# A change to a kernel

A Trainium2 kernel in Tile. Each change is traced through the code before it is run; then its result is given, and at the end why.

## The inputs

From the reference program:

~~~python
D_MODEL = 1024
BATCH = 1
SEQ = 256
DEPTH = 2
A_HEADS = 4
A_DK = 64
A_DV = 64
B_HEADS = 8
B_GROUPS = 2
B_HPG = B_HEADS // B_GROUPS
B_DH = 64
C_HEADS = 4
C_DH = 64
MIX_WIDTH = A_HEADS * A_DV + B_HEADS * B_DH + C_HEADS * C_DH
D_FF = 4 * D_MODEL
ROPE_THETA = 500000.0
ROT_DIM = B_DH // 4
EPS = 1e-6
NEG_BIG = -1e30
POS_BIG = 1e30
TINY = 1e-30
HGRN_CHUNK = 64
CMP_BLOCK = 32
CMP_STRIDE = 16
CMP_HIDDEN = 128
SEL_BLOCK = 64
SEL_TOPK = 16
WINDOW = 512
NSA_QBLOCK = 64
FOX_QBLOCK = 128
IN_SPLIT = (
    A_HEADS * A_DK, A_HEADS * A_DK, A_HEADS * A_DV, A_HEADS * A_DV,
    B_HEADS * B_DH,
    B_GROUPS * B_DH, B_GROUPS * B_DH,
    B_GROUPS * B_DH, B_GROUPS * B_DH,
    B_GROUPS * B_DH, B_GROUPS * B_DH,
    3 * B_HEADS,
    C_HEADS * C_DH, C_HEADS * C_DH, C_HEADS * C_DH, C_HEADS,
)
IN_WIDTH = sum(IN_SPLIT)
CTX_LEN = 256
GRID_W = 64
HALF = 0.5
D_FF_2 = 2816
N_ADA = 9
CONV_CH = 384
CONV_K = 31
N_HEADS = 8
Q_LORA = 384
KV_LORA = 256
QK_NOPE = 64
def setup_inputs(seed=0):
    out = dict(first_inputs(seed))
    for name, value in second_inputs(seed + 1).items():
        if name != "x":
            out[name + "_2"] = value
    return out
def setup_inputs(seed=0):
    import zlib
    import numpy as np
    out = dict(_drawn_inputs(seed))
    spreads = {}
    factors = {'norm1_g': 2.701,
     'hgrn_lb_logits': 4.128,
     'hgrn_onorm_g': 7.458,
     'nsa_qn_g': 8.0,
     'nsa_kn_g': 8.0,
     'nsa_cmp_pos': 8.0,
     'fox_qn_g': 8.0,
     'fox_kn_g': 8.0,
     'fox_fb': 54.104,
     'ctx_2': 8.0,
     'c_ctx_2': 3.484,
     'b_ada_2': 5.036,
     'g_ffn1_2': 8.0,
     'g_mix_2': 8.0,
     'b_dw_2': 63.257,
     'ln_g_conv_2': 64.0,
     'ln_b_conv_2': 64.0,
     'b_pw_conv_2': 50.68,
     'g_qnorm_2': 8.0,
     'w_uq_2': 4.855,
     'g_kvnorm_2': 8.0,
     'b_fourier_2': 57.067,
     'b_bgate_2': 41.358,
     'g_ffn2_2': 8.0,
     'g_final_2': 7.745}
    for name, (base, spread) in spreads.items():
        noise = np.random.default_rng([zlib.crc32(name.encode()), seed]).standard_normal(out[name].shape)
        drawn = base * np.exp(spread * noise) if base else spread * noise
        out[name] = jnp.asarray(drawn.astype(out[name].dtype))
    for name, factor in factors.items():
        out[name] = (out[name] * factor).astype(out[name].dtype)
    return out
~~~

## The kernel

This version passes the check below. Parts that the changes do not touch are left out, as marked.

~~~python
import numpy as np
import concourse.bass as bass
import concourse.tile as tile
from concourse import mybir
F32 = mybir.dt.float32
F32R = mybir.dt.float32r
BF16 = mybir.dt.bfloat16
U8 = mybir.dt.uint8
U32 = mybir.dt.uint32
I32 = mybir.dt.int32
AF = mybir.ActivationFunctionType
ALU = mybir.AluOpType
AX = mybir.AxisListType
DEPTH = 2
D = 1024
T = 256
# ... lines 17 to 19 left out
CH = 1024
DFF = 4096
DFF2 = 2816
NF2 = DFF2 // 128
NHEAD = 8
CONVC = 384
CK = 31
LAYERS1 = 2
LAYERS2 = 2
AHEAD = 2
NC = 512
NP = 0
# ... lines 32 to 38 stand in the diff
TMI = -9
TAIL = 1
PZ = ((1, 3), (3,))
FP = (2, 5, 7)
AH1 = 1
FOXI = (-1, 1)
HGI = 3
ZP = (1, 2, 3)
NAT = (2, 3)
WARM0 = 12
NJ = 1
MORE1 = ((0, 2), (0, 1))
# ... lines 51 to 56 left out
def _tiles(w, groups):
    k, m = w.shape
    t = w.reshape(k // 128, 128, m // 128, 128)
    parts = []
    for g in groups:
        parts.append(t[:, :, g, :].transpose(1, 0, 2, 3).reshape(128, -1))
    return np.concatenate(parts, axis=1)
def _vec(v):
    return v.reshape(-1, 128).T
OFF1 = np.cumsum([0, 256, 256, 256, 256, 512, 128, 128, 128, 128, 128, 128, 24, 256, 256, 256, 4])
(AQ, AFO, AI, AG, BQ, BKC, BVC, BKS, BVS, BKW, BVW, BG, CQ, CKO, CV, CF) = OFF1[:16]
def _cols1():
    r = lambda a, n: np.arange(a, a + n)
    q = [np.concatenate([r(BQ + j * 64, 64), r(BQ + (4 + j) * 64, 64)]) for j in range(4)]
# ... lines 71 to 73 left out
def _host1(a, out):
    cols = np.concatenate(_cols1())
    r = lambda s, n: np.arange(s, s + n)
    tm2 = np.concatenate([r(BVS, 128), r(BVW, 128), r(BG, 24), r(CF, 4)])
    tm1 = np.concatenate([r(AI, 256), r(CV, 256)])
    rows = np.concatenate([r(0, 256)] + [np.concatenate([r(256 + j * 64, 64), r(512 + j * 64, 64)]) for j in range(4)]
                          + [r(768, 256)])
    for l in range(DEPTH):
        w = a['w_in'][l]
        out[f'w_in{l}'] = _tiles(w[:, cols], W1_GROUPS)
        out[f'w_tm1_{l}'] = w[:, tm1].reshape(8, 128, 512).transpose(1, 0, 2).reshape(128, -1)
        out[f'w_tm2_{l}'] = w[:, tm2].reshape(8, 128, 284).transpose(1, 0, 2).reshape(128, -1)
        wo = a['w_o'][l][rows]
        wo = np.concatenate([wo[k * 128:(k + 1) * 128] for k in WO_K], axis=0)
        out[f'w_o{l}'] = np.concatenate([_tiles(wo[:768], [list(range(8))]), _tiles(wo[768:], [[i] for i in range(8)])], axis=1)
        out[f'w_up{l}'] = _tiles(a['w_up'][l], [[0, 1, 2, 3]] + [[i] for i in range(4, 32)])
        wd = a['w_down'][l]
        out[f'w_dn{l}'] = np.concatenate([_tiles(wd[h * 2048:(h + 1) * 2048], [[i] for i in range(8)]) for h in range(2)], axis=1)
        w1 = a['nsa_cmp_w1'][l].reshape(2, 2, 16, 64, 128)
        out[f'cmp_w1_{l}'] = w1.transpose(1, 3, 0, 2, 4).reshape(128, 2 * 16 * 128)
        out[f'cmp_w2_{l}'] = a['nsa_cmp_w2'][l].transpose(1, 0, 2).reshape(128, 128)
# ... lines 95 to 98 left out
def _layout():
    o = 0
    for n, w in (('n1', 8), ('n2', 8), ('qn', 1), ('kn', 1), ('fqn', 1), ('fkn', 1), ('on', 1), ('fb', 4), ('pos', 64)):
# ... lines 102 to 105 left out
    for n, w in (('gf1', 8), ('gmix', 8), ('gf2', 8), ('bada', 72), ('bdw', 3), ('lng', 3), ('lnb', 3), ('bpw', 8),
                 ('gq', 3), ('gkv', 2), ('bfo', 8), ('bbg', 24), ('wdw', 93)):
# ... lines 108 to 116 left out
def _params(a):
    cols = []
    dup = lambda v: np.concatenate([v, v])[:, None]
    for l in range(DEPTH):
        pos = a['nsa_cmp_pos'][l].reshape(2, 2, 16, 64)
        pos = pos.transpose(3, 1, 0, 2).reshape(64, 64)
        cols += [_vec(a['norm1_g'][l]), _vec(a['norm2_g'][l]), dup(a['nsa_qn_g'][l]), dup(a['nsa_kn_g'][l]),
                 dup(a['fox_qn_g'][l]), dup(a['fox_kn_g'][l]), dup(a['hgrn_onorm_g'][l]),
                 np.broadcast_to(a['fox_fb'][l], (128, 4)), np.concatenate([pos, pos], axis=0)]
    for l in range(DEPTH):
        cols += [_vec(a['g_ffn1_2'][l]), _vec(a['g_mix_2'][l]), _vec(a['g_ffn2_2'][l]), _vec(a['b_ada_2'][l]),
                 _vec(a['b_dw_2'][l]), _vec(a['ln_g_conv_2'][l]), _vec(a['ln_b_conv_2'][l]), _vec(a['b_pw_conv_2'][l]),
                 _vec(a['g_qnorm_2'][l]), _vec(a['g_kvnorm_2'][l]), _vec(a['b_fourier_2'][l]), _vec(a['b_bgate_2'][l]),
                 a['w_dw_2'][l].reshape(CK, 3, 128).transpose(2, 1, 0).reshape(128, 93)]
    lb = a['hgrn_lb_logits'].reshape(2, 2, 128).transpose(2, 0, 1).reshape(128, 4)
    cols += [lb, _vec(a['g_final_2'])]
    return np.concatenate(cols, axis=1)
def _host2(a, out):
    r = lambda s, n: np.arange(s, s + n)
    zero = np.zeros((D, 64), a['w_in_2'].dtype)
    perm = np.concatenate([r(8, 8), r(0, 8), r(24, 8), r(16, 8)])
    for l in range(DEPTH):
        out[f'w_ada{l}'] = a['w_ada_2'][l].T.reshape(72, 128, D).transpose(1, 0, 2).reshape(128, -1)
        for f in (1, 2):
            w1 = a[f'w1_ffn{f}_2'][l].reshape(D, NF2, 1, 128)
            w3 = a[f'w3_ffn{f}_2'][l].reshape(D, NF2, 1, 128)
            w = np.concatenate([w1, w3], axis=2).reshape(D, 2 * DFF2)
            out[f'w13_{f}_{l}'] = _tiles(w, [[0, 1, 2]] + [[i] for i in range(3, 2 * NF2)])
            w2 = a[f'w2_ffn{f}_2'][l]
            out[f'w2_{f}_{l}'] = np.concatenate([_tiles(w2[h * DFF2 // 2:(h + 1) * DFF2 // 2], [[i] for i in range(8)]) for h in range(2)], axis=1)
# ... lines 147 to 149 left out
                w[:, 384:512], w[:, 0:128], w[:, 512:640], w[:, 128:256], w[:, 640:768], w[:, 256:384], w[:, 1440:1952]]
        out[f'w_in2_{l}'] = _tiles(np.concatenate(cols, axis=1), [[0, 1, 2]] + [[i] for i in range(3, 16)])
        uq = a['w_uq_2'][l].reshape(384, 8, 96)
        uq = np.concatenate([uq, uq[:, :, 64 + perm]], axis=2).reshape(384, 1024)
        out[f'w_uq{l}'] = _tiles(uq, [[i] for i in range(8)])
        ukv = a['w_ukv_2'][l].reshape(256, 8, 128)
        uk = ukv[:, :, :64].reshape(256, 512)
        out[f'w_uk{l}'] = _tiles(uk, [[i] for i in range(4)])
        uv = ukv[:, :, 64:].reshape(2, 128, 512)
        out[f'w_uv{l}'] = uv.transpose(1, 0, 2).reshape(128, 1024)
        bg = a['w_bgate_2'][l].reshape(D, 3, 8, 128).transpose(0, 2, 1, 3).reshape(D, 3 * D)
# ... lines 161 to 168 stand in the diff
def _consts():
    f = np.float32
    eye = np.eye(128)
    com = np.concatenate([eye, np.ones((128, 128)),
                          np.concatenate([np.zeros((128, 128)), np.where(np.tril(np.ones((128, 128))) > 0, 0.0, NEG)], axis=1)],
                         axis=1).astype(f)
    half = 8
    inv = np.power(f(500000.0), -np.arange(0, 16, 2, dtype=f) / f(16)).astype(f)
    t = np.arange(T)
    def rope(pos):
        ang = (pos.astype(f)[None, :] * inv[:, None]).astype(f)
        c, s = np.cos(ang.astype(np.float64)), np.sin(ang.astype(np.float64))
        cc = np.ones((64, len(pos)))
        ss = np.zeros((64, len(pos)))
# ... lines 183 to 186 left out
    cend = np.arange(16) * 16 + 31
    c2, s2 = rope(cend)
    perm = np.zeros((128, 128))
# ... lines 190 to 193 left out
    bd = np.zeros((128, 128))
    bd[:64, :64] = bd[64:, 64:] = 1 / 64
    s_, t_ = np.meshgrid(np.arange(128), np.arange(T), indexing='ij')
    tri = (t_ >= s_).astype(f)
    n = np.arange(16)
    valid = (n[None, None, :] < 15) & (cend[None, None, :] <= (np.arange(2)[None, :, None] * 128 + np.arange(128)[:, None, None]))
    cmul = valid.reshape(128, 32).astype(f)
    cadd = np.where(valid, 0.0, NEG).reshape(128, 32)
    oh = np.zeros((128, 4))
    oh[:4] = np.eye(4)
    oh[32:36] = -np.eye(4)
    o, parts = 0, []
    for nm, v in (('c', c1), ('s', s1), ('cc', c2), ('cs', s2), ('perm', perm), ('bd', bd), ('tri', tri),
                  ('cmul', cmul), ('cadd', cadd), ('oh', oh)):
        CB1[nm] = (o, v.shape[1])
        o += v.shape[1]
        parts.append(v.astype(f))
    cb1 = np.concatenate(parts, axis=1)
    mk = []
    for i in range(7):
        b = 1 << i
        s_, t_ = np.meshgrid(np.arange(128), [t for t in range(128) if t & b], indexing='ij')
        mk.append((s_ // (2 * b) == t_ // (2 * b)) & (s_ % (2 * b) < b))
# ... lines 217 to 226 stand in the diff
    ar, ac = row[:, None] * inv, col[:, None] * inv
    ang = np.concatenate([ar, ar, ac, ac], axis=1).astype(np.float64).T
    sg = np.where((np.arange(32) % 16) < 8, -1.0, 1.0)[:, None]
    tab = np.zeros((128, T))
# ... lines 231 to 237 stand in the diff
    cb2 = np.concatenate(parts, axis=1)
    return {'k_com': com, 'k_b1': cb1, 'k_mask': mk, 'k_b2': cb2}
class Stream:
    def __init__(self, k, ap, width=128, per=None):
        self.k, self.ap, self.w = k, ap, width
        self.per = per or CH // width
        self.n = ap.shape[1] // width
        self.i = 0
        self.first = None
    def ahead(self):
        self.first = self.k.load(self.ap[:, :self.per * self.w], self.per * self.w)
        return self
    def next(self):
        i = self.i
        self.i += 1
        c, j = divmod(i, self.per)
        if j == 0:
            n = min(self.per, self.n - i) * self.w
            self.hi, self.lo = self.first or self.k.load(self.ap[:, i * self.w:i * self.w + n], n)
# ... lines 257 to 262 stand in the diff
        P = lambda **kw: ctx.enter_context(tc.tile_pool(**kw))
        self.pc = P(name="consts", bufs=1)
        self.ps_ = P(name="sb", bufs=1)
        self.pp = P(name="psum", bufs=1, space=bass.MemoryType.PSUM)
        self.tabled, self.preload = [], None
        self.loads, self.spare = 0, True
        self.nbuf = NB
        self.pbuf = dict(pa=4, pb=2, po=1, ad=1)
    def U(self, shape, dt=F32, tag='u', name='u'):
        return self.ps_.tile(shape, dt, name=name, tag=tag, bufs=self.nbuf[tag])
    def S(self, w, name='s'):
        return self.ps_.tile([128, w], F32, name=name, tag='ti' if w <= 32 else 'sm', bufs=self.nbuf['ti' if w <= 32 else 'sm'])
    def PS(self, tag, n=512, name='p'):
        t = self.pp.tile([128, 512], F32, name=f"{tag}_{name}", tag=tag, bufs=self.pbuf[tag])
        return t if n == 512 else t[:, :n]
    def load(self, ap, n):
        nc = self.nc
        self.loads += 1
        if self.spare and self.loads % 5 in SPARE:
            raw = self.U([128, 3, 512], F32, 'G', 'wr').rearrange("p a b -> p (a b)")
        else:
            raw = self.U([128, CH], F32, 'wr', 'wr')
        nc.sync.dma_start(raw[:, :n], ap)
# ... lines 286 to 291 stand in the diff
        self.nc.scalar.copy(hi, src)
        self.mark = self.nc.vector.tensor_sub(lo, src, hi)
    def tables(self, name):
        p = self.nc.scalar.preload_act_table_set(name)
        for i in self.tabled:
            self.follow(p, i)
        self.tabled = [p]
        self.preload = p
    def follow(self, later, earlier):
        self.tc.add_manual_dep(later.ins, earlier.ins.name,
                               mybir.DependencyInfo(mybir.DependencyClass.NoSync, mybir.DependencyReason.DATA),
                               reason="order of activation tables")
# ... lines 304 to 308 left out
    def mm(self, o, l, r, start=True, stop=True, skip=False):
        return self.nc.tensor.matmul(o, l, r, start=start, stop=stop, skip_group_check=skip)
    def burst(self, products):
        first = None
        for f in products:
            if first is None:
# ... lines 315 to 320 left out
    def mm3(self, o, wh, wl, ah, al, start, stop, loose=False):
        for i, (w, a) in enumerate(((wh, ah), (wh, al), (wl, ah))):
            s = start and i == 0
            if loose:
                self.mm(o, w, a, s, True, not s)
            else:
                self.mm(o, w, a, s, stop and i == 2)
    def groups(self, ws, outs, kt, act, kouter=False, at=None):
        seen = set()
        if kouter:
            for k in range(kt):
                if at and k == at[0]:
                    at[1]()
                for m, (o, bank) in enumerate(outs):
                    wh, wl = ws.next()
                    self.mm3(o, wh, wl, *act(k), start=k == 0 and bank not in seen, stop=False, loose=True)
                    seen.add(bank)
        else:
            for o, _ in outs:
                for k in range(kt):
                    wh, wl = ws.next()
                    self.mm3(o, wh, wl, *act(k), start=k == 0, stop=k == kt - 1)
    def rstd(self, ms, n, scale, name='r'):
        nc = self.nc
        r, t = self.U([128, n], name=name), self.U([128, n], name='rt')
        self.act(r, ms, AF.Ln, bias=self.eps, scale=scale)
        self.act(r, r, AF.Exp, bias=self.lnh, scale=-0.5)
        self.act(t, r, AF.Square, scale=2.0 * scale ** 0.5)
        nc.vector.scalar_tensor_tensor(t, ms, EPS / scale, t, op0=ALU.add, op1=ALU.mult)
        nc.vector.scalar_tensor_tensor(r, t, 3.0, r, op0=ALU.subtract, op1=ALU.mult, reverse0=True)
# ... lines 351 to 362 left out
    def setup(self):
        nc, a = self.nc, self.a
        T_ = lambda shape, dt, name: self.pc.tile(shape, dt, name=name)
# ... lines 366 to 371 left out
        def ld(what):
# ... lines 373 to 378 left out
            elif what == 'w':
                self.ws = Stream(self, a['w_in0']).ahead()
# ... lines 381 to 400 left out
    def later(self):
        nc, a = self.nc, self.a
        self.cb = self.U([128, a['k_b1'].shape[1]], F32, 'cb', 'cb1')
        nc.sync.dma_start(self.cb, a['k_b1'])
# ... lines 405 to 412 left out
        for i in range(2):
            nc.vector.tensor_scalar(self.hwd[:, i], self.p2(i, 'wdw'), 0.5, None, op0=ALU.mult)
# ... lines 415 to 421 left out
    def p1(self, l, n, i=None):
        o, w = P1[n]
        o += l * P1['_'][1]
        return self.par[:, o:o + w] if i is None else self.par[:, o + i:o + i + 1]
    def p2(self, l, n, i=None):
        o, w = P2[n]
        o += 2 * P1['_'][1] + l * P2['_'][1]
        return self.par[:, o:o + w] if i is None else self.par[:, o + i:o + i + 1]
    def pg(self, n):
# ... lines 431 to 433 left out
    def c1(self, n):
        o, w = CB1[n]
        return self.cb[:, o:o + w]
    def c2(self, n):
        o, w = CB2[n]
        return self.cb[:, o:o + w]
    def lower_bounds(self):
        nc = self.nc
        lg = self.pg('lb').rearrange("p (d c) -> p d c", d=2)
# ... lines 443 to 455 left out
    def warm(self, n):
        p = self.PS('ad', name='nil')
# ... lines 458 to 478 left out
    def sums(self, sq):
        ms = self.PS('pb', 256, 'ms')
        for i, t in enumerate(sq):
# ... lines 482 to 488 left out
    def feed(self, st, m):
        nc, c = self.nc, slice(256, 512)
        g, S = st['g'], st['S']
        if g is not None:
# ... lines 493 to 496 left out
            nc.vector.scalar_tensor_tensor(lo, self.X[:, m, c], g[:, m:m + 1], hi, op0=ALU.mult, op1=ALU.subtract)
            S.append((hi, lo))
        self.square(c, st['sq'], m)
    def norm1(self, st):
        nc, X, g = self.nc, self.X, st['g']
        r = self.rstd(self.sums(st['sq']), 256, 1.0 / D)
        H = []
        for j in range(4):
# ... lines 505 to 507 left out
            for i in range(2):
                k = 2 * j + i
                nc.scalar.activation(hi[:, i], z[:, i], AF.Copy, scale=g[:, k:k + 1])
                nc.vector.scalar_tensor_tensor(lo[:, i], z[:, i], g[:, k:k + 1], hi[:, i], op0=ALU.mult, op1=ALU.subtract)
                H.append((hi[:, i], lo[:, i]))
        return H, r
    def head_norm(self, p, g, rope=True):
# ... lines 515 to 518 left out
        ms = self.PS('pb', name='hms')
# ... lines 520 to 522 left out
        if rope:
            sw = self.PS('pb', name='hsw')
# ... lines 525 to 535 left out
    def hgrn_gates(self, l, paf):
        nc, L = self.nc, self.lbt
        F, K = (self.U([128, 2, 256], name=n) for n in ('hgF', 'hgK'))
        v = paf.rearrange("p (a t) -> p a t", a=2)
        self.act(F, v, AF.Sigmoid)
        self.act(K, v, AF.Sigmoid, scale=-1.0)
        for pr in range(2):
            nc.vector.tensor_scalar(F[:, pr], F[:, pr], L[:, l, 1, pr:pr + 1], L[:, l, 0, pr:pr + 1], op0=ALU.mult, op1=ALU.add)
            nc.vector.tensor_scalar(K[:, pr], K[:, pr], L[:, l, 1, pr:pr + 1], None, op0=ALU.mult)
        nc.vector.tensor_scalar(F, F, TINY, None, op0=ALU.max)
        return F, K
    def hgrn_scores(self, F, K, Q):
        nc = self.nc
        SC = [self.U([128, 4, 128], name=f'sc{h}') for h in range(2)]
# ... lines 550 to 570 left out
        fl = lambda t: t.rearrange("p a t -> p (a t)")
# ... lines 572 to 601 left out
        for pr in range(2):
# ... lines 603 to 612 left out
        nc.vector.tensor_scalar(y, o, self.p1(l, 'on'), None, op0=ALU.mult)
# ... lines 614 to 618 left out
        hi, lo = self.U([128, 512], F32R, name='mxh'), self.U([128, 512], F32R, name='mxl')
# ... lines 620 to 625 left out
        nc.vector.tensor_reduce(m, v, axis=AX.X, op=ALU.max, negate=True)
# ... lines 627 to 638 left out
    def compress(self, l, pc):
# ... lines 640 to 643 left out
        for w in range(2):
            t2 = self.U([128, 16, 2, 16], name='t2')
# ... lines 646 to 653 left out
    def compress_hidden(self, l, T2):
# ... lines 655 to 671 left out
        nc.vector.tensor_reduce(x.rearrange("p (w n) -> p w n", w=2), ht.rearrange("p (w e n) -> p w n e", w=2, e=2),
                                axis=AX.X, op=ALU.add)
# ... lines 674 to 707 left out
        self.act(r, ms, AF.Ln, bias=self.eps)
# ... lines 709 to 716 left out
    def cmp_attention(self, kc, Q, G):
        nc = self.nc
        sc = []
# ... lines 720 to 728 left out
        for tt in range(2):
# ... lines 730 to 738 left out
        nc.vector.tensor_reduce(m, E3, axis=AX.X, op=ALU.max)
# ... lines 740 to 742 left out
        nc.vector.tensor_reduce(s, E3, axis=AX.X, op=ALU.add)
        nc.vector.tensor_scalar(s, s, TINY, None, op0=ALU.max)
        nc.vector.reciprocal(s, s)
        for tt in range(2):
# ... lines 747 to 749 left out
        for tt in range(2):
# ... lines 751 to 756 left out
        O, mix, held = {}, [], []
# ... lines 758 to 823 left out
    def fox_decay(self, l, pcf):
        nc = self.nc
        LF = []
        for tt in range(2):
            z, m, e = self.S(4, 'fz'), self.S(4, 'fm'), self.S(4, 'fe')
            nc.vector.tensor_tensor(z, pcf[tt], self.p1(l, 'fb'), ALU.add)
# ... lines 830 to 842 left out
        A = self.U([128, 256], name='fA')
# ... lines 844 to 846 left out
        R = []
# ... lines 848 to 855 left out
    def fox(self, l, Q, K, V, A, R):
        nc = self.nc
        O, mix, held = [], [], []
        def scores(hf):
# ... lines 860 to 872 left out
            sm = self.S(4, 's0')
# ... lines 874 to 917 left out
    def token_major(self, ws, H, n):
        ps = [self.PS('pa', n, 'tm') for _ in range(2)]
        for k in range(8):
            wh, wl = ws.next()
# ... lines 922 to 927 left out
    def block1(self, l, st, nxt, ws, between=None):
# ... lines 929 to 944 left out
        zf, zg = (self.U([128, 512], name='hgz') for _ in range(2))
# ... lines 946 to 950 left out
        F, K = self.hgrn_gates(l, zf)
# ... lines 952 to 970 left out
        V2, G = [], []
        for tt in range(2):
# ... lines 973 to 984 left out
        A, R = self.fox_decay(l, [t[:, 280:284] for t in tm2])
        Q = []
        for i in range(2):
            pc, o1 = pair()
# ... lines 989 to 992 left out
        pc, o1 = pair()
# ... lines 994 to 1016 left out
        def fill(i):
            step('fill')
            if i in FOXI:
                pc, o1 = pair()
# ... lines 1021 to 1029 left out
        def add(b, p, st, i=None):
# ... lines 1031 to 1036 left out
        ws = Stream(self, a[f'w_o{l}'])
        ps = [self.PS('pa', name='wo') for _ in range(4)]
# ... lines 1039 to 1049 left out
        ws = Stream(self, a[f'w_up{l}'])
# ... lines 1051 to 1059 left out
        for half in range(2):
            acts.clear()
            i0 = half * 8
            if half == 0:
                pa, o1 = pair()
                pb, o2 = pair()
# ... lines 1066 to 1095 left out
    def ada(self, l, groups):
        nc = self.nc
        for q in groups:
            for j in range(8 * q, 8 * q + 8):
                raw = self.U([128, 1024], F32, 'wa', 'wa')
# ... lines 1101 to 1117 left out
    def more(self, n):
        for _ in range(n):
            next(self.mods, None)
            self.given += 1
    def norm2(self, l, i, s, ms):
        nc, X = self.nc, self.X
        c = slice(s * 256, s * 256 + 256)
        R = self.rstd(ms, 256, 1.0 / D)
        if self.H is None:
            self.H = [[self.U([128, 512], F32R, name=n) for n in ('hh', 'hl')] for _ in range(8)]
        w = 1 - s
        A = lambda k: self.mod[l][:, 24 * i + 8 + k, w:w + 1]
        B = lambda k: self.mod[l][:, 24 * i + k, w:w + 1]
        Z = {}
        def scaled(k):
# ... lines 1133 to 1137 left out
            elif k < 8:
                Z[k] = self.U([128, 256], name='z')
                nc.vector.scalar_tensor_tensor(Z[k], X[:, k, c], A(k), R, op0=ALU.mult, op1=ALU.mult)
        yield
        scaled(0)
        scaled(1)
        for k, (hi, lo) in enumerate(self.H):
            if k == KS:
                yield
            if k // 2 in PZ[s]:
                nc.scalar.activation(Z[k], Z[k], AF.Identity, bias=B(k), scale=A(k))
                nc.scalar.copy(hi[:, c], Z[k])
                scaled(k + 2)
                nc.vector.tensor_sub(lo[:, c], Z[k], hi[:, c])
            else:
                nc.scalar.activation(hi[:, c], Z[k], AF.Identity, bias=B(k))
                scaled(k + 2)
                nc.vector.scalar_tensor_tensor(lo[:, c], Z[k], B(k), hi[:, c], op0=ALU.add, op1=ALU.subtract)
# ... lines 1156 to 1158 left out
    def both(self, ws, outs, H):
        w = [[ws.next() for _ in outs] for _ in range(8)]
        for s in range(2):
            c = slice(s * 256, s * 256 + 256)
            for k in range(8):
                for o, (wh, wl) in zip(outs, w[k]):
                    self.mm3(o[:, c], wh, wl, H[k][0][:, c], H[k][1][:, c], start=s + k == 0, stop=False, loose=True)
    def close(self, ws, n, kt, act, l, i, streams, nxt):
        nc = self.nc
        tokens = lambda s: slice(s * 256, s * 256 + 256)
        sq = {s: [] for s in streams}
        for m in range(8 - n):
            p = self.PS('pa', 256 * len(streams), 'c')
            self.groups(ws, [(p, 0)], kt, act)
# ... lines 1173 to 1179 left out
        w = [[ws.next() for _ in range(kt)] for _ in range(n)]
        ps = [self.PS('pa', 256 * len(streams), 'c') for _ in range(n)]
# ... lines 1182 to 1184 left out
        for j, s in enumerate(streams):
            c = tokens(j)
            for m in range(n):
                for k in range(kt):
                    wh, wl = w[m][k]
                    hi, lo = act(k)
                    self.mm3(ps[m][:, c], wh, wl, hi[:, c], lo[:, c], start=j + k == 0, stop=False, loose=True)
                    step += j
                    if nxt and step == NSTEP and j:
                        first = norm(streams[0])
                        next(first)
                        next(first)
                self.residual(l, i, 8 - n + m, ps[m][:, c], (s,), s * 256)
                if nxt:
                    self.square(tokens(s), sq[s], 8 - n + m, n)
        if nxt:
            second = norm(streams[-1])
            next(second)
# ... lines 1203 to 1206 left out
    def residual(self, l, i, m, p, streams, off=0):
        nc, X = self.nc, self.X
        for s in streams:
            c = slice(s * 256, s * 256 + 256)
            g = self.mod[l][:, 24 * i + 16 + m, 1 - s:2 - s]
            nc.vector.scalar_tensor_tensor(X[:, m, c], p[:, s * 256 - off:s * 256 - off + 256], g, X[:, m, c], op0=ALU.mult, op1=ALU.add)
    def ffn2(self, l, f, i, streams, nxt):
        nc, a = self.nc, self.a
        H = self.normed()
        c = slice(0, 512) if len(streams) == 2 else slice(256, 512)
# ... lines 1217 to 1219 left out
        ws = Stream(self, a[f'w13_{f}_{l}'])
        acts = []
        A = lambda: self.U([128, 512], F32R, name='ah')[:, :n]
        def glu(p1, p3):
# ... lines 1224 to 1226 left out
            hi, lo = A(), A()
            self.split(s, hi, lo)
            acts.append((hi, lo))
        w2 = Stream(self, a[f'w2_{f}_{l}'])
        for half in range(2):
            acts.clear()
            j0 = half * NF2 // 2
            if half == 0:
                ps = [self.PS('pa', n, 'f') for _ in range(4)]
                if len(streams) == 2:
                    self.both(ws, ps[:3], H)
                else:
                    self.groups(ws, [(p, j) for j, p in enumerate(ps[:3])], 8, act, kouter=True)
                self.groups(ws, [(ps[3], 0)], 8, act)
                glu(ps[0], ps[1])
                glu(ps[2], ps[3])
                j0 = 2
            for j in range(j0, (half + 1) * NF2 // 2):
                ps = [self.PS('pa', n, 'f') for _ in range(2)]
                self.groups(ws, [(p, 0) for p in ps], 8, act)
                glu(*ps)
                self.more(MORE[l][half])
            if half == 0:
                for m in range(8):
                    p = self.PS('pa', n, 'f')
                    self.groups(w2, [(p, 0)], NF2 // 2, lambda k: acts[k])
# ... lines 1253 to 1256 left out
    def norm_mid(self, ps, gains, width, nt):
        nc = self.nc
        ms = self.PS('pb', nt, 'mm')
        Y, started = [], False
        for i, p in enumerate(ps):
            sq, y = self.U([128, 512], name='nq')[:, :nt], self.U([128, 512], name='ny')[:, :nt]
            nc.scalar.activation(sq, p, AF.Square)
            nc.scalar.activation(y, p, AF.Copy, scale=gains[:, i:i + 1])
            if len(ps) == 3 and i == 1:
                nc.gpsimd.tensor_tensor(sq, sq, sq0, ALU.add)
            sq0 = sq
            if len(ps) == 2 or i:
                self.mm(ms, self.ones, sq, not started, i == len(ps) - 1)
                started = True
            Y.append(y)
        r = self.rstd(ms, nt, 1.0 / width, 'nr')
        out = []
        for y in Y:
            nc.vector.tensor_mul(y, y, r)
            hi, lo = self.U([128, 512], F32R, name='nh')[:, :nt], self.U([128, 512], F32R, name='nl')[:, :nt]
            self.split(y, hi, lo)
            out.append((hi, lo))
        return out
    def mixer2(self, l, nxt):
# ... lines 1281 to 1284 left out
        ns = len(streams)
        c0 = 256 if last else 0
        nt = 512 - c0
        act = lambda k: (H[k][0][:, c0:], H[k][1][:, c0:])
        lat = nt - 256
        ws = Stream(self, a[f'w_in2_{l}'])
        acc, cvs = [], []
        def conv_in(tag):
            pg = self.PS(tag, nt, 'z')
            self.groups(ws, [(pg, 0)], 8, act)
            t = self.U([128, 512], name='ct')[:, :nt]
            self.act(t, pg, AF.Tanh, scale=0.5)
            yield
            pa = self.PS(tag, nt, 'z')
            self.groups(ws, [(pa, 0)], 8, act)
            cv = self.ps_.tile([128, 2, 288], F32, name='cv', tag='cv', bufs=3)
            nc.gpsimd.memset(cv[:, :, 0:15], 0.0)
            nc.gpsimd.memset(cv[:, :, 271:286], 0.0)
            v = lambda x: x.rearrange("p (s t) -> p s t", t=256)
            nc.vector.scalar_tensor_tensor(cv[:, :ns, 15:271], v(t), 1.0, v(pa), op0=ALU.add, op1=ALU.mult)
            cvs.append(cv)
        def conv_taps(i, cv):
            yield
            ac = self.U([128, 512], name='ca')[:, :nt]
            v = ac.rearrange("p (s t) -> p s t", t=256)
            w = lambda k: self.hwd[:, l, i * CK + k:i * CK + k + 1]
            nc.vector.tensor_scalar(v, cv[:, :ns, 0:256], w(0), self.p2(l, 'bdw', i), op0=ALU.mult, op1=ALU.add)
            for k in range(1, CK):
                nc.vector.scalar_tensor_tensor(v, cv[:, :ns, k:k + 256], w(k), v, op0=ALU.mult, op1=ALU.add)
                yield
            acc.append(ac)
        def all_taps():
            for i in range(3):
                while len(cvs) <= i:
                    yield
                yield from conv_taps(i, cvs[i])
        def taps(n):
            for _ in range(n):
                next(conv, None)
        ps = [self.PS('pa', name='ckv') for _ in range(2)]
        pkr = self.PS('pa', name='kr')
        self.both(ws, ps + [pkr], H)
        ckv = self.norm_mid(ps, self.p2(l, 'gkv'), 256, 512)
        tab = self.c2('tab')
# ... lines 1329 to 1332 left out
        nc.vector.scalar_tensor_tensor(t[64:96], pkr[96:128, 256:512], scale, tab[96:128], op0=ALU.mult, op1=ALU.mult)
        nc.vector.scalar_tensor_tensor(kr[64:96, 256:512], pkr[64:96, 256:512], scale, tab[64:96], op0=ALU.mult, op1=ALU.mult)
        nc.vector.tensor_tensor(kr[64:96, 256:512], kr[64:96, 256:512], t[64:96], ALU.add)
        ps = [self.PS('pa', nt, 'cq') for _ in range(3)]
        self.groups(ws, [(p, 0) for p in ps], 8, act)
        cq = self.norm_mid(ps, self.p2(l, 'gq'), 384, nt)
        self.tables('exp_and_others')
        for _ in range(ZUP[l]):
            for _ in conv_in('pa'):
                pass
        conv = all_taps()
        wk, wq = Stream(self, a[f'w_uk{l}']), Stream(self, a[f'w_uq{l}'])
        wv = Stream(self, a[f'w_uv{l}'], 512)
        uv = [wv.next() for _ in range(2)]
        Vt = []
        for tt in range(4):
            p = self.PS('pa', name='uv')
            for k in range(2):
                s = slice(tt * 128, tt * 128 + 128)
                xh, xl = ckv[k][0][:, s], ckv[k][1][:, s]
                for i, (x, w) in enumerate(((xh, uv[k][0]), (xh, uv[k][1]), (xl, uv[k][0]))):
                    self.mm(p, x, w, k + i == 0, k == 1 and i == 2)
            v = self.U([128, 512], name='vt')
            nc.scalar.copy(v, p)
# ... lines 1357 to 1359 left out
        for i in range(4):
            p = self.PS('pa', name='uk')
            self.groups(wk, [(p, 0)], 2, lambda k: ckv[k])
# ... lines 1363 to 1370 left out
            taps(T1[l][1])
        for h in range(8):
            p = self.PS('pa', nt, 'uq')
            self.groups(wq, [(p, 0)], 3, lambda k: cq[k])
            q = self.U([128, 512], name='qt')
            nc.scalar.copy(q[0:64, :nt], p[0:64])
            if lat:
                nc.scalar.copy(q[64:96, 0:lat], p[64:96, 0:lat])
            t = self.U([128, 256], name='qr')
            nc.vector.tensor_tensor(t[64:128], p[64:128, lat:], tab[64:128], ALU.mult)
            nc.vector.tensor_tensor(q[64:96, lat:nt], t[64:96], t[96:128], ALU.add)
# ... lines 1382 to 1410 stand in the diff
        nc.vector.tensor_scalar(hb, self.p2(l, 'bbg'), 0.5, None, op0=ALU.mult)
        gates = []
        def branch_gates(tag):
            m = len(gates)
            gs = self.U([128, 3, 512], F32, 'G', 'gs')
            for b in range(3):
                p = self.PS(tag() if callable(tag) else tag, nt, 'bg')
                self.groups(wg, [(p, 0)], 8, act)
                self.act(gs[:, b, :nt], p, AF.Tanh, bias=hb[:, b * 8 + m:b * 8 + m + 1], scale=0.5)
                yield
            gates.append(gs)
        def others():
# ... lines 1423 to 1430 stand in the diff
        tag = ['ad']
        fill = others()
        con = []
        def conv_ln():
            taps(100)
            mu = self.PS('pb', nt, 'mu')
            t = self.U([128, 512], name='cs')[:, :nt]
            nc.gpsimd.tensor_tensor(t, acc[0], acc[1], ALU.add)
            for i, x in enumerate((t, acc[2])):
                self.mm(mu, self.ones, x, i == 0, i == 1)
            va = self.PS('pb', nt, 'va')
            for i in range(3):
                nc.vector.scalar_tensor_tensor(acc[i], mu, -1.0 / CONVC, acc[i], op0=ALU.mult, op1=ALU.add)
                sq = self.U([128, 512], name='cq')[:, :nt]
# ... lines 1445 to 1450 left out
            r = self.rstd_v(va, nt, 1.0 / CONVC)
            for i in range(3):
                y = acc[i]
                nc.vector.scalar_tensor_tensor(y, y, self.p2(l, 'lng', i), r, op0=ALU.mult, op1=ALU.mult)
                nc.vector.tensor_scalar(y, y, self.p2(l, 'lnb', i), None, op0=ALU.add)
                t = self.U([128, 512], name='cz')[:, :nt]
                self.act(t, y, AF.Tanh, scale=0.5)
                nc.vector.scalar_tensor_tensor(t, t, 1.0, y, op0=ALU.add, op1=ALU.mult)
                hi, lo = self.U([128, 512], F32R, name='coh')[:, :nt], self.U([128, 512], F32R, name='col')[:, :nt]
                self.split(t, hi, lo)
                con.append((hi, lo))
        def parts(t):
            hi, lo = self.U([128, 512], F32R, name='brh')[:, :nt], self.U([128, 512], F32R, name='brl')[:, :nt]
            self.split(t, hi, lo)
            return hi, lo
        att, units, O = [], [], {}
# ... lines 1467 to 1469 left out
        def scores(h, tt):
            p = self.PS('pa', name='sc')
            if tt is None:
# ... lines 1473 to 1477 left out
        def values(h, tt, P):
            hp, e = divmod(h, 2)
            if hp not in O:
                O[hp] = self.PS('po', nt, 'ao'), set(), []
            o, seen, Ts = O[hp]
            pt, T_ = self.transposes([P[:, j * 128:j * 128 + 128] for j in range(4)], 4, 'apt')
            nc.scalar.copy(T_, pt)
# ... lines 1485 to 1488 left out
            for dst, j0, n in ([(0, 0, 2), (128, 2, 2)] if tt is None else [(lat + tt * 128, 0, 4)]):
# ... lines 1490 to 1497 left out
            if tt == 1:
                att.append(parts(o))
        probs = {}
        for i in range(-AHEAD, len(units)):
            if i + AHEAD < len(units):
                probs[i + AHEAD] = scores(*units[i + AHEAD])
            if i < 0:
                continue
            values(*units[i], probs.pop(i))
            for _ in range(FILL[l][i % len(FILL[l])]):
                next(fill, None)
            taps(T1[l][3])
            if i == LN[l]:
                conv_ln()
            if i == len(units) - TAIL:
# ... lines 1513 to 1531 stand in the diff
            nc.gpsimd.tensor_tensor(y0, y0, y2, ALU.add)
            nc.vector.tensor_add(y0, y0, y1)
# ... lines 1534 to 1540 stand in the diff
    def att_probs(self, p, n, w):
        nc = self.nc
        v = p.rearrange("p (n w) -> p n w", n=n)
        m, s = self.S(n, 'am'), self.S(n, 'as')
        nc.vector.tensor_reduce(m, v, axis=AX.X, op=ALU.max, negate=True)
        P = self.U([128, 512], name='aP')
        for i in range(n):
            self.act(P[:, i * w:(i + 1) * w], v[:, i], AF.Exp, bias=m[:, i:i + 1], accum_out=s[:, i:i + 1])
        nc.vector.reciprocal(s, s)
        self.scale_p(P, n, w, s)
        return P
    def final(self):
        nc, X = self.nc, self.X
        self.tables('natural_log_exp_and_others')
        ms = self.sumsq(slice(256, 512))
        r = self.rstd(ms, 256, 1.0 / D)
        g = self.pg('gfin')
# ... lines 1558 to 1567 left out
    def program(self):
# ... lines 1569 to 1582 left out
        sts = [dict(sq=[], S=[], g=self.p1(l, 'n1') if l < LAYERS1 else None) for l in range(LAYERS1 + 1)]
        ws = self.ws
        for m in range(8):
            self.feed(sts[0], m)
        for l in range(LAYERS1):
            if l == LAYERS1 - 1:
                for m in range(8):
                    self.square(slice(0, 256), csq, m)
            self.block1(l, sts[l], sts[l + 1], ws if l == 0 else Stream(self, self.a[f'w_in{l}']), context if l == LAYERS1 - 1 else None)
        for _ in self.norm2(0, 0, 1, self.sums(sts[-1]['sq'])):
            pass
        cb2 = self.U([128, self.a['k_b2'].shape[1]], F32, 'cb', 'cb2')
        self.nc.sync.dma_start(cb2, self.a['k_b2'])
        self.cb = cb2
# ... lines 1597 to 1604 left out
def _pack(inputs):
    a = {n: np.asarray(v) for n, v in inputs.items()}
    out = {'xT': a['x'][0].T.reshape(8, 128, T).transpose(1, 0, 2).reshape(128, -1),
           'ctxT': a['ctx_2'][0].T.reshape(8, 128, T).transpose(1, 0, 2).reshape(128, -1),
           'cT': np.broadcast_to(np.concatenate([a['c_2'][0], a['c_ctx_2']]), (128, 2 * D)),
# ... lines 1610 to 1614 left out
def emit(tc, aps, out):
    from contextlib import ExitStack
    with ExitStack() as ctx:
        Kernel(tc, ctx, aps, out).program()
def kernel(**inputs):
    import concourse.bacc as bacc
    from concourse.bass_utils import run_bass_kernel_spmd
    arrays = _pack(inputs)
    nc = bacc.Bacc("TRN2", target_bir_lowering=False, num_devices=1)
    aps = {n: nc.dram_tensor(n, v.shape, mybir.dt.from_np(v.dtype), kind="ExternalInput").ap() for n, v in arrays.items()}
    out = nc.dram_tensor("out_0_dram", (128, 8 * T), F32, kind="ExternalOutput").ap()
# ... lines 1626 to 1629 left out
    return np.ascontiguousarray(np.asarray(y).reshape(128, 8, T).transpose(2, 1, 0).reshape(1, T, D))
~~~

## The check

Each version is built for the chip and then run in the instruction-level simulator with its race detector on. The run must end, and the outputs must be finite and agree with the reference within bounds. A version can fail by a data race, a semaphore race, a deadlock, NaN or inf, wrong values, a read of memory that it has not written, or a refusal by the build. The simulator fills memory that was never written with NaN and refuses most reads of bytes that still belong to an earlier tile. Tile gives a tile its slot at its first write; tiles of one tag take their slots in the order in which the code first writes them, while other ready work may be reordered; a deadlock over slots is found when the kernel is built. The race detector takes semaphore waits and drains, with what follows from them, as order. Queue order serves between TensorE's matmuls and transposes, except in the row-tile case below; on another engine it does not order a compute instruction's write after an earlier compute instruction's read, whatever the distance. It also counts as data races, when nothing orders them, two engines on one PSUM bank and 32-partition quadrant, reads included; two matmuls from different row tiles of one tiling mode into one bank and quadrant; and two Pool instructions in which different Q7 cores both read or both write the same 16 partitions, the cores being counted from each operand's start partition. A wait on an engine's compute instruction covers its earlier compute instructions. Most reads of SBUF or PSUM bytes last written under another tensor's name are refused, padding included.

## Change 1, to the kernel above

~~~diff
--- before.py
+++ after.py
@@ -32,7 +32,7 @@
 NSTEP = 1
 ORDER = ('02', 'g', '22', '44', 'w', 'c', 'p')
 SPARE = (1, 3)
-NB = dict(u=50, wa=2, wr=3, wh=3, wl=3, G=2, cv=3, sm=4, ti=20, cb=1)
+NB = dict(u=51, wa=2, wr=3, wh=3, wl=3, G=2, cv=3, sm=4, ti=20, cb=1)
 KS = 5
 HG = {'cmp': 1, 'tm2': 1, 'q': 1, 'kk': 1, 'tm1': 0, 'ca': 0, 'fill': 1}
 FOXP = 4
@@ -161,8 +161,15 @@
         out[f'w_bg{l}'] = _tiles(bg, [[i] for i in range(24)])
         pw = _tiles(a['w_pw_conv_2'][l], [[i] for i in range(8)]).reshape(128, 8, 3, 128)
         om = _tiles(a['w_o_mla_2'][l], [[i] for i in range(8)]).reshape(128, 8, 4, 128)
-        fo = _tiles(a['w_fourier_2'][l], [[i] for i in range(8)]).reshape(128, 8, 4, 128)
-        out[f'w_mix{l}'] = np.concatenate([pw, om, fo], axis=2).reshape(128, 8 * 11 * 128)
+        out[f'w_mix{l}'] = np.concatenate([pw, om], axis=2).reshape(128, 8 * 7 * 128)
+        wf = a['w_fourier_2'][l].reshape(4, 128, D)
+        c = np.arange(64)
+        fo = np.concatenate([wf[:, c].reshape(256, D), wf[:, np.where(c > 0, 128 - c, 0)].reshape(256, D)], axis=0)
+        ny = np.zeros((128, D), wf.dtype)
+        for p in range(2):
+            mid = wf[2 * p:2 * p + 2, 64]
+            ny[32 * p:32 * p + 2] = ny[64 + 32 * p:66 + 32 * p] = mid
+        out[f'w_fo{l}'] = _tiles(np.concatenate([fo, ny], axis=0), [[i] for i in range(8)])
         out[f'w_out{l}'] = _tiles(a['w_out_2'][l], [[i] for i in range(8)])
 CB1 = {}
 CB2 = {}
@@ -217,10 +224,11 @@
     mk = np.concatenate(mk, axis=1).astype(np.uint32)
     cc = np.arange(128)
     ang = 2 * np.pi * ((cc[:, None] * cc[None, :]) % 128) / 128
-    dc = np.concatenate([np.cos(ang), np.sin(ang)], axis=1)
+    dc = np.concatenate([np.cos(ang[:, :1]) / 2, np.cos(ang[:, 1:64]), np.cos(ang[:, 64:65]), np.sin(ang[:, 1:64])], axis=1)
     ang = 2 * np.pi * ((t[:, None] * t[None, :]) % T) / T
     sc = 1 / np.sqrt(128.0 * T)
-    dt = np.stack([np.cos(ang) * sc, -np.sin(ang) * sc], axis=0).reshape(2, 2, 128, T).transpose(2, 0, 1, 3).reshape(128, 1024)
+    dtc = (np.cos(ang) * sc)[:, 0:129].reshape(2, 128, 129).transpose(1, 0, 2).reshape(128, 258)
+    dts = (-np.sin(ang) * sc)[:, 1:128].reshape(2, 128, 127).transpose(1, 0, 2).reshape(128, 254)
     row = (t // 64).astype(f)
     col = (t % 64).astype(f)
     inv = (f(1.0) / np.power(f(10000.0), np.arange(8, dtype=f) * f(2.0) / f(16))).astype(f)
@@ -231,7 +239,7 @@
     tab[64:96] = np.cos(ang)
     tab[96:] = np.sin(ang) * sg
     o, parts = 0, []
-    for nm, v in (('dc', dc), ('dt', dt), ('tab', tab)):
+    for nm, v in (('dc', dc), ('dtc', dtc), ('dts', dts), ('tab', tab)):
         CB2[nm] = (o, v.shape[1])
         o += v.shape[1]
         parts.append(v.astype(f))
@@ -257,6 +265,14 @@
             self.first = None
         s = slice(j * self.w, (j + 1) * self.w)
         return self.hi[:, s], self.lo[:, s]
+class Folded(Stream):
+    def next(self):
+        i, j = divmod(self.i, 5)
+        if j == 0:
+            self.hi, self.lo = self.k.load_folded(self.ap[:, i * 640:i * 640 + 640])
+        self.i += 1
+        s = slice(*((640, 768), (768, 896), (256, 384), (384, 512), (512, 640))[j])
+        return self.hi[:, s], self.lo[:, s]
 class Kernel:
     def __init__(self, tc, ctx, aps, out):
         self.tc, self.nc, self.a, self.out = tc, tc.nc, aps, out
@@ -286,6 +302,17 @@
         hi, lo = self.U([128, CH], F32R, 'wh', 'wh'), self.U([128, CH], F32R, 'wl', 'wl')
         for c in range(0, n, NC):
             c = slice(c, min(c + NC, n))
+            self.split(raw[:, c], hi[:, c], lo[:, c])
+        return hi, lo
+    def load_folded(self, ap):
+        nc = self.nc
+        raw = self.U([128, CH], F32, 'wr', 'wr')
+        nc.sync.dma_start(raw[:, 0:640], ap)
+        hi, lo = self.U([128, CH], F32R, 'wh', 'wh'), self.U([128, CH], F32R, 'wl', 'wl')
+        a, b = raw[:, 0:256], raw[:, 256:512]
+        nc.gpsimd.tensor_tensor(raw[:, 640:896], a, b, ALU.add)
+        nc.gpsimd.tensor_tensor(b, a, b, ALU.subtract)
+        for c in (slice(640, 896), slice(256, 640)):
             self.split(raw[:, c], hi[:, c], lo[:, c])
         return hi, lo
     def split(self, src, hi, lo):
@@ -1382,29 +1409,57 @@
             Qh.append(q)
             taps(T1[l][2])
         dc = self.c2('dc')
-        dt = self.c2('dt').rearrange("p (c a t) -> p c a t", c=2, a=2)
-        zf, fou = [], []
-        def fourier(g):
-            p = self.PS('ad', nt, 'zf')
-            self.groups(ws, [(p, 0)], 8, act)
-            t = self.U([128, 512], name='zf')[:, :nt]
-            nc.scalar.copy(t, p)
-            zf.append(t)
-            yield
+        dtc = self.c2('dtc').rearrange("p (a t) -> p a t", a=2)
+        dts = self.c2('dts').rearrange("p (a t) -> p a t", a=2)
+        zf, fcos, fsin = [], [], []
+        ny = self.U([128, 258], F32R, name='ny')
+        nc.gpsimd.memset(ny.bitcast(F32), 0.0)
+        def halves(p, n):
+            w = 129 if n == 129 else 128
+            x = [self.U([128, 2, w], F32R, name=m) for m in ('brh', 'brl')[:ns]]
+            if n < w:
+                for t in x:
+                    nc.gpsimd.memset(t[:, :, 0:1].bitcast(F32), 0.0)
+            hi, lo = x if ns == 2 else (x[0][:, 0:1], x[0][:, 1:2])
+            self.split(p, hi[:, :, w - n:], lo[:, :, w - n:])
+            return x if ns == 2 else x[0]
+        def fourier(pr):
+            for g in range(2):
+                p = self.PS('ad', nt, 'zf')
+                self.groups(ws, [(p, 0)], 8, act)
+                t = self.U([128, 512], name='zf')[:, :nt]
+                nc.scalar.copy(t, p)
+                zf.append(t)
+                yield
             As = []
             for s in range(ns):
-                p = self.PS('pa', name='fa')
+                p = self.PS('pa', name='fa').rearrange("p (a c g n) -> p a c g n", a=2, c=2, g=2)
                 for tt in range(2):
-                    self.mm(p[:, tt * 256:tt * 256 + 256], zf[g][:, s * 256 + tt * 128:s * 256 + tt * 128 + 128], dc)
-                A = self.U([128, 512], name='fa')
+                    for g in range(2):
+                        t0 = s * 256 + tt * 128
+                        self.mm(p[:, tt, :, g], zf[2 * pr + g][:, t0:t0 + 128], dc.rearrange("p (c n) -> p c n", c=2))
+                A = self.U([128, 2, 2, 2, 64], name='fa')
                 nc.scalar.copy(A, p)
                 As.append(A)
-            p = self.PS('pa', nt, 'fb')
+            yield
+            pc, p2 = self.PS('pa', name='fc')[:, :129 * ns].rearrange("p (s t) -> p s t", s=ns), self.PS('pa', name='fs')
+            ps, pn = (v.rearrange("p (s t) -> p s t", s=ns) for v in (p2[:, :127 * ns], p2[0:2, 254:254 + 129 * ns]))
+            fl = lambda v: v.rearrange("p g n -> p (g n)")
             for s in range(ns):
-                for i in range(4):
-                    tt, c = divmod(i, 2)
-                    self.mm(p[:, s * 256:s * 256 + 256], As[s][:, tt * 256 + c * 128:tt * 256 + c * 128 + 128], dt[:, c, tt], i == 0, i == 3)
-            fou.append(parts(p))
+                for tt in range(2):
+                    self.mm(pc[:, s], fl(As[s][:, tt, 0]), dtc[:, tt], s + tt == 0, True, s + tt > 0)
+            for s in range(ns):
+                for tt in range(2):
+                    self.mm(ps[:, s], fl(As[s][:, tt, 1]), dts[:, tt], s + tt == 0, True, s + tt > 0)
+            for s in range(ns):
+                for tt in range(2):
+                    self.mm(pn[:, s], As[s][:, tt, 1, :, 0], dtc[:, tt], False, True, True)
+            fcos.append(halves(pc, 129))
+            fsin.append(halves(ps, 127))
+            v = ny[:, :129 * ns].rearrange("p (s t) -> p s t", s=ns)
+            r = 32 * pr
+            nc.scalar.copy(v[r:r + 2], pn)
+            nc.vector.tensor_sub(v[64 + r:66 + r], pn, v[r:r + 2])
         self.spare = False
         wg = Stream(self, a[f'w_bg{l}'])
         hb = self.S(24, 'hb')
@@ -1423,8 +1478,8 @@
             for _ in range(3 - ZUP[l]):
                 yield from conv_in('ad')
                 yield
-            for g in range(4):
-                yield from fourier(g)
+            for pr in range(2):
+                yield from fourier(pr)
                 yield
             for _ in range(2):
                 yield from branch_gates(lambda: tag[0])
@@ -1513,19 +1568,47 @@
                 tag[0] = 'pa'
         for _ in fill:
             pass
-        wm, ys = Stream(self, a[f'w_mix{l}']), []
+        wm, wf, ys = Stream(self, a[f'w_mix{l}'], per=7), Folded(self, a[f'w_fo{l}'], per=5), []
         for m in range(8):
             while len(gates) < min(8, m + 2):
                 for _ in branch_gates('pa'):
                     pass
             gs = gates[m]
-            pc, pm, pf = self.PS('pa', nt, 'yc'), self.PS('pa', nt, 'ym'), self.PS('pa', nt, 'yf')
+            pc, pm = self.PS('pa', nt, 'yc'), self.PS('pa', nt, 'ym')
             self.groups(wm, [(pc, 0)], 3, lambda k: con[k])
             self.groups(wm, [(pm, 0)], 4, lambda k: att[k])
-            self.groups(wm, [(pf, 0)], 4, lambda k: fou[k])
-            y0, y1, y2 = (self.U([128, 512], name=f'y{j}')[:, :nt] for j in range(3))
+            pf, pg = self.PS('pa', 258, 'yf'), self.PS('pb', 256, 'yg')
+            pairs = lambda t: t.rearrange("p (s t) -> p s t", s=2)
+            for o, F in ((pf, fcos), (pg, fsin)):
+                for k in range(2):
+                    wh, wl = wf.next()
+                    if ns == 2:
+                        self.mm3(pairs(o), wh, wl, *F[k], k == 0, o is pg and k == 1)
+                    else:
+                        self.mm(pairs(o), wh, F[k], k == 0, False)
+                        self.mm(pairs(o), wl, F[k], False, o is pg and k == 1)
+            for i, w in enumerate(wf.next()):
+                self.mm(pf, w, ny, False, i == 1)
+            y0, y1, y2 = (self.U([128, 512], name=f'y{j}') for j in range(3))
+            t2, u2 = y0[:, 256:], y1[:, 256:]
+            y0, y1, y2 = (y[:, :nt] for y in (y0, y1, y2))
             nc.scalar.activation(y0, pc, AF.Identity, bias=self.p2(l, 'bpw', m), scale=0.5)
-            nc.scalar.activation(y2, pf, AF.Identity, bias=self.p2(l, 'bfo', m))
+            bfo = self.p2(l, 'bfo', m)
+            v = y2.rearrange("p (s t) -> p s t", s=ns)
+            if ns == 2:
+                nc.scalar.copy(y1[:, 0:256], pg)
+                t, u = (x.rearrange("p (s t) -> p s t", s=ns) for x in (pf, y1[:, 0:256]))
+                nc.scalar.activation(v[:, :, 128:129], t[:, :, 128:129], AF.Identity, bias=bfo)
+                nc.vector.scalar_tensor_tensor(v[:, :, 0:128], t[:, :, 0:128], bfo, u, op0=ALU.add, op1=ALU.add)
+                nc.vector.scalar_tensor_tensor(v[:, :, 255:128:-1], t[:, :, 1:128], bfo, u[:, :, 1:128], op0=ALU.add, op1=ALU.subtract)
+            else:
+                nc.scalar.copy(t2[:, 0:129], pf[:, 129:])
+                nc.vector.scalar_tensor_tensor(t2[:, 0:129], pf[:, 0:129], bfo, t2[:, 0:129], op0=ALU.add, op1=ALU.add)
+                nc.scalar.copy(u2[:, 0:128], pg[:, 128:])
+                nc.vector.tensor_add(u2[:, 0:128], u2[:, 0:128], pg[:, 0:128])
+                nc.vector.tensor_add(y2[:, 0:128], t2[:, 0:128], u2[:, 0:128])
+                nc.vector.tensor_sub(y2[:, 255:128:-1], t2[:, 1:128], u2[:, 1:128])
+                nc.scalar.copy(y2[:, 128:129], t2[:, 128:129])
             nc.vector.scalar_tensor_tensor(y0, gs[:, 0, :nt], 1.0, y0, op0=ALU.add, op1=ALU.mult)
             nc.vector.scalar_tensor_tensor(y1, gs[:, 1, :nt], 1.0, pm, op0=ALU.add, op1=ALU.mult)
             nc.vector.scalar_tensor_tensor(y2, gs[:, 2, :nt], 1.0, y2, op0=ALU.add, op1=ALU.mult)
@@ -1534,7 +1617,7 @@
             hi, lo = self.U([128, 512], F32R, name='yh')[:, :nt], self.U([128, 512], F32R, name='yl')[:, :nt]
             self.split(y0, hi, lo)
             ys.append((hi, lo))
-        self.dbg = dict(att=att, fou=fou, con=con, ys=ys)
+        self.dbg = dict(att=att, con=con, ys=ys)
         wo = Stream(self, a[f'w_out{l}'])
         self.spare = True
         self.close(wo, 3, 8, lambda k: ys[k], l, 1, streams, nxt)
~~~

### Trace

1. Hunks in order.
- `NB`: `u` goes from 50 to 51 slots, 2 KiB more per partition.
- `_host2`: `w_mix` becomes 7 tiles per output block. The new `w_fo` holds 5 tiles: head rows, mirrored rows, Nyquist rows.
- `_consts`: `dc` is 128 wide, `dtc` 258, `dts` 254.
- `Folded` and `load_folded`: tags `wr`, `wh`, `wl`, and two Pool operations.
- `fourier(pr)`: `ny`, `halves`, PSUM `ad` and `pa`, u tiles `fcos` and `fsin`.
- `others`: two pairs instead of four groups.
- Output loop: `pf` in `pa`, `pg` in `pb`, then unfolding into `y2`.
- `dbg` drops `fou`.

2. Space. `k_b2` was 256+1024+256 = 1536 columns and is now 128+258+254+256 = 896. The `cb` slot takes the maximum with `k_b1`, whose printed parts (tables of 256, 128, 128, 256, 32, 32, 4 and small ones) come to about 1124 columns if `c1` and `s1` are 256 wide. About 1.6 KiB is given back against 2 KiB taken. Growth is small; the full total cannot be formed.

3. Weight layout. `_tiles` on 640 rows gives `(5,128,8,128)`, so each block is 640 columns and 8 blocks make 5120. `Folded.next` at i=0 loads 0:640, at i=5 loads 640:1280, at i=35 loads 4480:5120. Tiles 0 and 1 are channels 0..63 of groups (0,1) and (2,3). Tiles 2 and 3 are channels 128-c, with channel 0 for c=0. The sum goes to `raw[:, 640:896]`, the difference in place to 256:512, and Nyquist stays at 512:640. The splits cover 640:896 and 256:640, which is every range that `next` returns. 896 fits in `CH`.

4. Are the two Pool operations ordered? The second writes `b`, which the first reads, and both operands start at partition 0, so each core serves the same partitions. The GPSIMD queue alone would not order the write after the read, but both go through one Tile-tracked tile, which receives its dependency waits. In the second, input `b` and output `b` have the same pattern element by element.

5. Could `wh`/`wl` with 3 slots deadlock over three streams? In trip m, `wg` takes 8 tiles per group from 1024-column loads, `wm` takes 3+4 = 7 from an `per=7` load, and `wf` takes 2+2+1 = 5. Each load is consumed wholly before the next of its stream, so none is held across a trip.

6. First transform. `dc` viewed as `(c n)` is 2×64: cosines 0..63 with n=0 halved, then cosine 64 followed by sines 1..63. `p[:, tt, :, g]` is `[128,2,64]`, matching the moving operand. Four matmuls per `s` fill 512 columns. Each uses `start`, but each is a complete group, so clearing the bank's bits loses nothing. `A` is 2·2·2·64 = 512 elements, one u slot, and its four free dims are contiguous.

7. Second transform and accumulation bits. For ns=2 `pc` uses 258 columns; `p2` holds `ps` at 0:254 and `pn` at 254:512, exactly one bank. The first `ps` matmul has M=128 and clears the whole bank in all four quadrants. Later `ps` and `pn` matmuls have no start: the first at each column overwrites, the second tt adds. Could `pn` run before that clear? It needs the same `As[0]` as the first `ps` matmul and stands later in the code; the Trainium skill's PSUM page has matmuls start and complete in program order. All use K=128, so no second row tile exists. `pn` has M=2 and sets bits only in quadrant 0 at its own columns.

8. `halves`. For n=129, w=129 and all columns are written by the split. For n=127, w=128; Pool zeroes column 0 and the split fills 1:128. Every byte of each `F[k]` operand is therefore written under its name. For ns=1 one tile has hi in row 0 and lo in row 1; `p` is `[128,1,n]` and matches.

9. `ny`. Memset covers all 258 columns. Pair 0 writes rows 0:2 and 64:66, pair 1 rows 32:34 and 96:98; host rows `32p` and `64+32p` agree. The subtraction reads PSUM at partition 0 and only one SBUF tensor, so there is no quadrant clash of SBUF inputs. Reads of `p2` by ScalarE and VectorE touch one bank: `halves` ends with a VectorE read, then `nc.scalar.copy(v[r:r+2], pn)` follows. Tile serialises different engines on one bank within a tensor. The Pool memset takes an fp32 view of an F32R tile; the values are zero, so rounding has no effect.

10. Is the algebra right? cos is even under n→128-n and sin odd, so weights w_n+w_(128-n) and w_n-w_(128-n) are proper. At n=0 the sum is 2w_0 against a halved cosine; the difference is exactly 0, which cancels the Nyquist row sitting in `fsin`. The cosine part is even in t, the sine part odd: out(t)=P+Q and out(256-t)=P-Q. Slice `255:128:-1` has 127 elements, 255..129, paired with 1..127. Column 128 is written separately, with the bias.

11. Output loop, ns=2. `pf` opens at k=0 and is closed by the second `ny` matmul; `pg` closes at k=1. `pf` holds 258 and `pg` 256 columns, each within a bank. `y1[:, 0:256]` receives `pg` before it is read and is later wholly rewritten by the gate product on `pm`. The ScalarE read of `pf` column 128 and the VectorE reads fall under the same bank tracking. Each VectorE instruction has one PSUM tensor.

12. ns=1. wh and wl each multiply [hi|lo]; adding the halves gives the full product. `ny[:, 129:258]` keeps its zeros. `t2` and `u2` are columns 256:512 of `y0` and `y1`, written by ScalarE copies before reads, 129 and 128 columns wide. `y2` gets 0:128, 128 and 129:256, so all of it.

13. PSUM slots: the loop now needs two long `pa` tiles plus `pf`, as before, and `pg` in `pb` with 2 slots, whose `conv_ln` users are finished. `fourier` holds two `pa` tiles but no yield separates their write from their reads. The eight Fourier yields in `others` remain eight.

14. u slots at those yields: formerly 1..8 Fourier tiles; now, with `ny`, 2,3,3,5,6,7,7,9, at most one more each, matched by 51. Between yields 2 and 3 the transient is 5 (`ny`, two `zf`, two `As`) against 3, but the later transients peak at 9, the former peak too. Some users of u are left out, so this is not proven at every point.

15. Weighed: no fault follows from the printed lines. The riskiest new access is `pn` sharing a bank with `ps` without its own start; `s + tt == 0` on the earlier `ps` matmul closes it. Residual risks are u-slot pressure and operand rules on odd widths or reversed slices, on which the Trainium skill does not say. The forecast is a pass.

Verdict before the run: it passes the check (chance of passing: 80 in 100).

### Result

The version deadlocked.

~~~text
DeadlockException: Deadlock detected!
Tile wa_15654 (needed by I-15655, InstDMACopy from kernel.py::1128) is waiting for a slot of tag 'wa' (without tag= or offset=, a tile's tag is its name) of pool 'sb' (bufs=2); all of that tag's slots are held by wa_15573, wa_15577.
Tile y2_14528 (needed by I-14531, InstActivation from kernel.py::1601) is waiting for a slot of tag 'u' of pool 'sb' (bufs=51); all of that tag's slots are held by brh_12671, brh_12893, brh_12897, brh_12937, brh_13159, brh_13163, brh_13202, brh_13512, brl_12672, brl_12894, brl_12898, brl_12938, brl_13160, brl_13164, brl_13203, brl_13513, coh_13301, coh_13310, coh_13319, col_13302, col_13311, col_13320, hh_11499, hh_11501, hh_11503, hh_11505, hh_11507, hh_11509, hh_11511, hh_11513, hl_11500, hl_11502, hl_11504, hl_11506, hl_11508, hl_11510, hl_11512, hl_11514, ny_12351, y0_14526, y1_14527, yh_1 [cut]
Tile gs_14543 (needed by I-14577, InstActivation from kernel.py::332) is waiting for a slot of tag 'G' of pool 'sb' (bufs=2); all of that tag's slots are held by gs_14189, gs_14366.
Tile pa_bg_14612 (needed by I-14621, InstMatmult from kernel.py::337) is waiting for a slot of tag 'pa' of pool 'psum' (bufs=4); all of that tag's slots are held by pa_bg_14544, pa_bg_14578, pa_yf_14500, pa_ym_14470.
Tile wh_14724 (needed by I-14726, InstTensorCopy from kernel.py::319) is waiting for a slot of tag 'wh' (without tag= or offset=, a tile's tag is its name) of pool 'sb' (bufs=3); all of that tag's slots are held by wh_14615, wh_14650, wh_14681.
Tile wr_14830 (needed by I-14831, InstDMACopy from kernel.py::301) is waiting for a slot of tag 'wr' (without tag= or offset=, a tile's tag is its name) of pool 'sb' (bufs=3); all of that tag's slots are held by wr_14722, wr_14753, wr_14795.
If the tiles on a line above must be live at the same time, raise bufs= for their tag or give some of them another tag.
  line 1709, in kernel: with tile.TileContext(nc) as tc:
~~~

## Trying a fix

On the `u` line `y2` waits while all 51 slots are held; the list is cut. At `m` = 5 the count is 16 `hh`/`hl`, 16 `brh`/`brl`, 6 `coh`/`col`, `ny`, `y0`, `y1`, leaving 10: five earlier `yh`/`yl` pairs. `nc.scalar.copy(y1[:, 0:256], pg)` makes `y1` a temporary that must outlive `y2`'s first write. `H` is freed only by the eighth gate, whose `gs` needs the `G` slot that trip 5 still reads: a circle. Before, 48 held plus `y0` and `y2` made 50, and `y1` could take `y2`'s slot after the Pool add. A repair must let `y2` form without `y1`. A 52nd slot would cost 2 KiB of an unknown total, so the unfolding is rewritten inside `y2`.

~~~diff
--- before.py
+++ after.py
@@ -1597,9 +1597,8 @@
             v = y2.rearrange("p (s t) -> p s t", s=ns)
             if ns == 2:
-                nc.scalar.copy(y1[:, 0:256], pg)
-                t, u = (x.rearrange("p (s t) -> p s t", s=ns) for x in (pf, y1[:, 0:256]))
-                nc.scalar.activation(v[:, :, 128:129], t[:, :, 128:129], AF.Identity, bias=bfo)
-                nc.vector.scalar_tensor_tensor(v[:, :, 0:128], t[:, :, 0:128], bfo, u, op0=ALU.add, op1=ALU.add)
-                nc.vector.scalar_tensor_tensor(v[:, :, 255:128:-1], t[:, :, 1:128], bfo, u[:, :, 1:128], op0=ALU.add, op1=ALU.subtract)
+                t, u = pairs(pf), pairs(pg)
+                nc.scalar.activation(v[:, :, 0:129], t, AF.Identity, bias=bfo)
+                nc.vector.tensor_sub(v[:, :, 255:128:-1], v[:, :, 1:128], u[:, :, 1:128])
+                nc.vector.tensor_add(v[:, :, 0:128], v[:, :, 0:128], u)
             else:
                 nc.scalar.copy(t2[:, 0:129], pf[:, 129:])
~~~

At `m` = 5, 49 held slots plus `y0` and `y2` make 51. `y2` is gated, added into `y0` and freed; `y1` takes that slot, then `yh`. The `G` slot is free by then, so the last gate runs and releases `H` for `yl`. With `ns` = 1 there are four fewer Fourier tiles. The mirrored half is formed before the first half is overwritten, with one PSUM input each. The margin is zero, and later faults may have been hidden. Chance of passing: 77 in 100.

The patched version passed the check.

The build now orders all instructions and the check passes; the patched version was not run on a chip. The patch cures the fault for the check: with `ns` = 2, `y2` forms without a temporary. No part of the change is given up; the first half's sum only waits until the mirrored half has been formed. Staging `pg` inside `y2` would mend it too by the same count. That a repair must let `y2` form without `y1` was too strong: by that count a 52nd slot would also break the circle, if the space allows it. That trip 5 runs with no spare slot rests on the count, which fills the cut end of the message's list by inference and was not tested alone.

## Why change 1 failed

The rule comes from the check: a tile takes its slot at its first write, and tiles of one tag are first written in code order, so a waiting first write also holds back the later ones. Before the change `y1` was the last of the three `y` tiles to be first written, and the work on `y0` and `y2` up to their sum did not need it: `nc.gpsimd.tensor_tensor(y0, y0, y2, ALU.add)` could run first and release a slot.

On a chip. The build stops while the instructions are being ordered, so no program exists and nothing reaches a chip.

The trace in hindsight. Steps 14 and 11 stopped short. Step 11 saw that "`y1[:, 0:256]` receives `pg` before it is read" and closed on values and banks, never asking what an earlier first write does to slots. Step 14 counted `u` only at and between the yields of `others` and took "at most one more each, matched by 51" as enough. Those counts hold, and the step granted that users of `u` in left-out lines kept them from being proven everywhere, but the printed output loop was not counted.

The printed code allowed that count. `while len(gates) < min(8, m + 2)` puts the last reader of `H` at the eighth gate, and `G=2` keeps that gate behind trip 5's products. Two free slots were then left for three tiles, where the order of first writes decides. With `ns` = 2 the patched version restores the order in which `y1` comes last of the three. The `ns` = 1 branch still writes `y1` before `y2`, and its four fewer Fourier tiles leave room for all three.

Step 15's "no fault follows from the printed lines" was therefore false, although the step did list u-slot pressure as a residual risk.

To carry over. When a change moves a tile's first write earlier, as borrowing a later temporary for scratch does, recount the tag's slots at the tightest trip and check the new order of first writes. Where the slots do not suffice for all the tiles at once, the tile that must wait must not be what every holder needs before it can be released.
